# A change to a kernel

A Trainium2 kernel in Tile. Each change is traced through the code before it is run; then its result is given, and at the end why.

## The inputs

From the reference program:

~~~python
D_MODEL = 1024
BATCH = 1
SEQ = 512
DEPTH = 1
HG_HEADS = 4
HG_KEY_DIM = 128
HG_VAL_DIM = 128
HG_CHUNK = 64
HG_QK_W = HG_HEADS * HG_KEY_DIM
HG_V_W = HG_HEADS * HG_VAL_DIM
ATT_Q_HEADS = 8
ATT_KV_HEADS = 2
ATT_HEAD_DIM = 64
ATT_GROUP = ATT_Q_HEADS // ATT_KV_HEADS
ATT_Q_W = ATT_Q_HEADS * ATT_HEAD_DIM
ATT_KV_W = ATT_KV_HEADS * ATT_HEAD_DIM
WINDOW = 128
ATT_BLOCK = 128
ROPE_THETA = 500000.0
ROPE_DIM = ATT_HEAD_DIM // 4
N_EXPERTS = 32
TOP_K = 4
D_EXPERT = D_MODEL
SWIGLU_ALPHA = 1.702
SWIGLU_LIMIT = 7.0
MOE_BLOCK = 128
EPS = 1e-6
IN_WIDTHS = (HG_QK_W, HG_QK_W, HG_V_W, HG_V_W, ATT_Q_W, ATT_KV_W, ATT_KV_W, D_MODEL, D_MODEL)
IN_WIDTH = HG_QK_W * 2 + HG_V_W * 2 + ATT_Q_W + ATT_KV_W * 2 + D_MODEL * 2
kernel_name = 'hybrid_hgrn2_swa_sink_moe_adaln'
_drawn_inputs = setup_inputs
def setup_inputs(seed: int = 0) -> dict:
    key = jax.random.key(seed)
    ks = jax.random.split(key, 24)
    D = D_MODEL
    f32 = jnp.float32
    def dense(k, shape, fan_in, scale=1.0):
        return jax.random.normal(k, shape, f32) * (scale * fan_in ** -0.5)
    def gain(k, shape):
        return 1.0 + 0.02 * jax.random.normal(k, shape, f32)
    x = jax.random.normal(ks[0], (BATCH, SEQ, D), f32)
    c = jax.random.normal(ks[1], (BATCH, D), f32)
    positions = (jax.random.randint(ks[2], (BATCH, 1), 0, 4096, dtype=jnp.int32)
                 + jnp.arange(SEQ, dtype=jnp.int32)[None, :]).astype(jnp.int32)
    return {
        'x': x,
        'c': c,
        'positions': positions,
        'w_ada': dense(ks[3], (DEPTH, D, 6 * D), D, 0.5),
        'b_ada': 0.02 * jax.random.normal(ks[4], (DEPTH, 6 * D), f32),
        'norm1_gain': gain(ks[5], (DEPTH, D)),
        'w_in': dense(ks[6], (DEPTH, D, IN_WIDTH), D),
        'lower_bound_logits': 0.1 * jax.random.normal(ks[7], (DEPTH + 1, HG_QK_W), f32),
        'hg_norm_gain': gain(ks[8], (DEPTH, HG_VAL_DIM)),
        'w_hg_branch': dense(ks[9], (DEPTH, HG_V_W, D), HG_V_W),
        'q_norm_gain': gain(ks[10], (DEPTH, ATT_HEAD_DIM)),
        'k_norm_gain': gain(ks[11], (DEPTH, ATT_HEAD_DIM)),
        'attn_sinks': jax.random.normal(ks[12], (DEPTH, ATT_Q_HEADS), f32),
        'w_attn_branch': dense(ks[13], (DEPTH, ATT_Q_W, D), ATT_Q_W),
        'w_out': dense(ks[14], (DEPTH, D, D), D),
        'norm2_gain': gain(ks[15], (DEPTH, D)),
        'w_router': dense(ks[16], (DEPTH, D, N_EXPERTS), D),
        'b_router': 0.01 * jax.random.normal(ks[17], (DEPTH, N_EXPERTS), f32),
        'w_up': dense(ks[18], (DEPTH, N_EXPERTS, D, 2 * D_EXPERT), D),
        'b_up': 0.01 * jax.random.normal(ks[19], (DEPTH, N_EXPERTS, 2 * D_EXPERT), f32),
        'w_down': dense(ks[20], (DEPTH, N_EXPERTS, D_EXPERT, D), D_EXPERT),
        'b_down': 0.01 * jax.random.normal(ks[21], (DEPTH, N_EXPERTS, D), f32),
    }
def setup_inputs(seed=0):
    import zlib
    import numpy as np
    out = dict(_drawn_inputs(seed))
    spreads = {}
    factors = {'norm1_gain': 8.0,
     'lower_bound_logits': 8.0,
     'hg_norm_gain': 8.0,
     'q_norm_gain': 8.0,
     'k_norm_gain': 8.0,
     'attn_sinks': 64.0,
     'norm2_gain': 19.934,
     'b_router': 44.072,
     'b_up': 64.0,
     'b_down': 200.0}
    for name, (base, spread) in spreads.items():
        noise = np.random.default_rng([zlib.crc32(name.encode()), seed]).standard_normal(out[name].shape)
        drawn = base * np.exp(spread * noise) if base else spread * noise
        out[name] = __import__('jax').numpy.asarray(drawn.astype(out[name].dtype))
    for name, factor in factors.items():
        out[name] = (out[name] * factor).astype(out[name].dtype)
    return out
~~~

## The kernel

This version passes the check below. Parts that the changes do not touch are left out, as marked.

~~~python
import math
from collections import deque
from contextlib import ExitStack
import numpy as np
import concourse.bass as bass
import concourse.tile as tile
from concourse import mybir
from concourse.bass import ds
F32 = mybir.dt.float32
F16 = mybir.dt.float16
BF = mybir.dt.bfloat16
I32 = mybir.dt.int32
# ... lines 13 to 15 left out
OP = mybir.AluOpType
AX = mybir.AxisListType
PSUM = bass.MemoryType.PSUM
D = 1024
S = 512
NT = 4
KT = 8
H = 4
NE = 32
# ... lines 25 to 27 left out
SW = 2.0 ** 11
SH = 2.0 ** 5
SH2 = 2.0 ** 4
SACT = 2.0 ** 4
# ... lines 32 to 36 left out
def block_body(tc, x, c, positions, w_ada, b_ada, norm1_gain, w_in, lower_bound_logits, hg_norm_gain,
               w_hg_branch, q_norm_gain, k_norm_gain, attn_sinks, w_attn_branch, w_out, norm2_gain,
               w_router, b_router, w_up, b_up, w_down, b_down, out,
               C=96, NS=9, NH=4, NEX=NE, dbg=None):
    nc = tc.nc
    dbg = dbg or {}
    V, A, G, T, SP = nc.vector, nc.scalar, nc.gpsimd, nc.tensor, nc.sync
    x2 = x.rearrange("b s d -> (b s) d")
    out2 = out.rearrange("b s d -> (b s) d")
    wup = w_up.rearrange("l e k f -> (l e) k f")
    wdn = w_down.rearrange("l e f d -> (l e) f d")
    def rows(ap, n):
        return bass.AP(tensor=ap.tensor, offset=ap.offset, ap=[[128, n], [1, 128]])
    def bcast(ap, n, off=0):
        return bass.AP(tensor=ap.tensor, offset=ap.offset + off, ap=[[0, 128], [1, n]])
    top = ExitStack()
    with top:
        const = top.enter_context(tc.tile_pool(name="const", bufs=1))
        ring = top.enter_context(tc.tile_pool(name="ring", bufs=1))
        dram = top.enter_context(tc.tile_pool(name="dram", bufs=1, space=bass.MemoryType.DRAM))
        right = ExitStack()
        free_slots = deque(ring.tile([128, 2048], F32, name=f"slot{i}") for i in range(NS))
        pending = deque()
        ready = {}
        staged = [0, NS - NH, 0]
        def pump():
            while pending and len(free_slots) > staged[2] and staged[0] < staged[1]:
                key, fn = pending.popleft()
                t = free_slots.popleft()
                staged[0] += 1
                fn(t)
                ready[key] = t
        def queue(key, fn):
            pending.append((key, fn))
# ... lines 71 to 74 left out
        def hl_take():
            t = free_slots.popleft()
            return t, t.bitcast(F16)
# ... lines 78 to 80 left out
        def more_slots(pool, name, n, cap, reserve=0):
            staged[2] = reserve
            for i in range(n):
                free_slots.append(pool.tile([128, 2048], F32, name=f"{name}{i}"))
            staged[1] = cap
            pump()
        def dview(ap, off, dims):
            return bass.AP(tensor=ap.tensor, offset=ap.offset + off, ap=dims)
        def q_ada1(k):
            def fn(t):
                v = t.rearrange("p (k s f) -> p k s f", k=8, s=2)
                for s, col in ((0, 1024), (1, 0)):
                    SP.dma_start(v[:, :, s, :], dview(w_ada, col + 128 * k, [[6144, 128], [128 * 6144, 8], [1, 128]]))
            queue(("ada1", k), fn)
        def q_w0(j):
            queue(("w0", j), lambda t: SP.dma_start(
                t[:, :1536].rearrange("p (k f) -> p k f", k=2),
                dview(w_in, 256 * j * WIN_W + C_AQ, [[WIN_W, 128], [128 * WIN_W, 2], [1, 768]])))
        def q_win(c0):
            queue(("win", c0), lambda t: SP.dma_start(
                t.rearrange("p (k f) -> p k f", k=8),
                dview(w_in, c0, [[WIN_W, 128], [128 * WIN_W, 8], [1, 256]])))
        def q_ada2(q, j):
            queue(("ada2", q, j), lambda t: SP.dma_start(
                t.rearrange("p (k f) -> p k f", k=2),
                dview(w_ada, 256 * j * 6144 + 1024 * (2 + q), [[6144, 128], [128 * 6144, 2], [1, 1024]])))
        def q_br(name, ap, j):
            queue((name, j), lambda t: SP.dma_start(
                t.rearrange("p (k f) -> p k f", k=4),
                dview(ap, 512 * j, [[1024, 128], [128 * 1024, 4], [1, 512]])))
        def q_bra(j):
            def fn(t):
                v = t.rearrange("p (k f) -> p k f", k=4)
                for g in range(2):
                    SP.dma_start(v[64 * g:64 * g + 64], dview(
                        w_attn_branch, 256 * g * 1024 + 512 * j, [[1024, 64], [64 * 1024, 4], [1, 512]]))
            queue(("wa", j), fn)
        def q_wout(j):
            queue(("wo", j), lambda t: SP.dma_start(
# ... lines 120 to 129 stand in the diff
            queue(("bdn",), fn2)
        def q_up(e, k):
            queue(("up", e, k), lambda t: SP.dma_start(
                t, dview(w_up, (e * 1024 + 128 * k) * 2048, [[2048, 128], [1, 2048]])))
        def q_dn(e, j):
            queue(("dn", e, j), lambda t: SP.dma_start(
                t.rearrange("p (k f) -> p k f", k=2),
                dview(w_down, (e * 1024 + 256 * j) * 1024, [[1024, 128], [128 * 1024, 2], [1, 1024]])))
        for k, j in ((0, 0), (1, None), (2, 1), (3, None), (4, 2), (5, None), (6, 3), (7, None)):
# ... lines 139 to 146 left out
        for i, c0 in enumerate(win_order):
# ... lines 148 to 150 left out
            q_win(c0)
            for _ in range(ADA_AT.get(i, 0)):
                q_ada2(*a2.pop(0))
# ... lines 154 to 158 left out
        for e in range(NEX):
            if e + 1 < NEX:
# ... lines 161 to 166 left out
        pool0 = right.enter_context(tc.tile_pool(name="first", bufs=1, side="right"))
        xt = [pool0.tile([128, D], F32, name=f"xt{t}") for t in range(NT)]
# ... lines 169 to 174 left out
        posi = pool0.tile([4, 128], I32, name="posi")
        A.dma_start(posi, rows(positions, 4))
        for t in range(NT):
            SP.dma_start(xt[t], x2[128 * t:128 * t + 128, :])
        pump()
        jp = pool0.tile([128, 128], F32, name="jp")
        G.iota(jp, pattern=[[1, 128]], base=0, channel_multiplier=-1, allow_small_or_imprecise_dtypes=True)
        ident = const.tile([128, 128], F32, name="ident")
        V.tensor_scalar(ident, jp, 0.0, None, op0=OP.is_equal)
# ... lines 184 to 193 left out
        mod1 = const.tile([128, 2, KT], F32, name="mod1")
# ... lines 195 to 203 left out
        G.dma_start(qkg[:, 0, :], bcast(q_norm_gain, 64))
        G.dma_start(qkg[:, 8, :], bcast(k_norm_gain, 64))
        G.dma_start(sinks, bcast(attn_sinks, 8))
        G.dma_start(brow, bcast(b_router, NE))
# ... lines 208 to 212 left out
        T.transpose(b[:, :73], vec[:73, :], ident[:73, :73])
        V.tensor_copy(vt, b[:, :73])
        cT = vt[:, 56:64]
        A.activation(small[:, 0:8], cT, AF.Sigmoid)
        V.tensor_mul(cs, cT, small[:, 0:8])
        def rsqrt(dst, src, scale, tmp):
            V.tensor_scalar(src, src, scale, EPS, op0=OP.mult, op1=OP.add)
            V.tensor_scalar(dst.bitcast(I32), src.bitcast(I32), 1, None, op0=OP.arith_shift_right)
            V.tensor_scalar(dst.bitcast(I32), dst.bitcast(I32), -1.0, 1597463007.0, op0=OP.mult, op1=OP.add)
            V.tensor_scalar(src, src, -0.5, None, op0=OP.mult)
            for _ in range(3):
                if src.shape[-1] == 1:
                    V.tensor_scalar(tmp, dst, dst, src, op0=OP.mult, op1=OP.mult)
                else:
                    V.tensor_mul(tmp, dst, dst)
                    V.tensor_mul(tmp, tmp, src)
                V.scalar_tensor_tensor(dst, tmp, 1.5, dst, op0=OP.add, op1=OP.mult)
        sq = pool0.tile([128, D], F32, name="sqx")
        ssx = const.tile([128, 16], F32, name="ssx")
        sq2 = pool0.tile([128, D], F32, name="sqx2")
        for tp in range(2):
# ... lines 234 to 240 left out
            rsqrt(rx, ss, 1.0 / D, tx)
            for t in (2 * tp, 2 * tp + 1):
                if tp:
                    V.tensor_scalar(xt[t], xt[t], ssx[:, 4 + t:5 + t], None, op0=OP.mult)
                else:
                    A.activation(xt[t], xt[t], AF.Copy, scale=ssx[:, 4 + t:5 + t])
        hT = pa.tile([128, 2, KT, S], F16, name="hT")
        def ada1(k):
            st = ready.pop(("ada1", k))
            v = st.rearrange("p (k f) -> p k f", k=8)
            accs = []
            if NP1:
# ... lines 253 to 255 left out
                G.tensor_mul(pr, v[:, k0:, :], cs[:, k0:, None].to_broadcast([128, NP1, 256]))
# ... lines 257 to 280 left out
        def make_h(k, bk):
            hf = pool0.tile([128, S], F32, name="h32", bufs=2)
# ... lines 283 to 286 left out
        def split(key, n, view_in=None, view_hi=None, keep=False):
            st = ready.pop(key)
            slot, hl = hl_take()
            src = st[:, :n] if view_in is None else view_in(st)
            hi, lo = hl[:, :n], hl[:, 2048:2048 + n]
            if view_hi is not None:
                hi, lo = view_hi(hi), view_hi(lo)
# ... lines 294 to 368 left out
        V.tensor_tensor(mx, l0, l1, op=OP.max)
# ... lines 370 to 381 left out
        V.tensor_scalar(tri, jp, 0.0, None, op0=OP.is_gt)
        up_mask = pool0.tile([128, 128], F32, name="up_mask")
        V.tensor_scalar(up_mask, jp, 0.0, None, op0=OP.is_gt)
        ji = pool0.tile([128, 128], I32, name="ji")
        G.iota(ji, pattern=[[1, 128]], base=0, channel_multiplier=0)
        pi = pool0.tile([128, 1], I32, name="pi")
        G.iota(pi, pattern=[[0, 1]], base=0, channel_multiplier=1)
        lev_mask = {}
        pj = pool0.tile([128, 128], I32, name="pj")
        G.iota(pj, pattern=[[0, 128]], base=0, channel_multiplier=1)
        xr = pool0.tile([128, 128], I32, name="xr")
        V.tensor_tensor(xr, ji, pj, op=OP.bitwise_xor)
# ... lines 394 to 406 left out
        hg = right.enter_context(tc.tile_pool(name="hgrn", bufs=1, side="right", reuse_waits="tile"))
        hq = hg.tile([128, H, S], F32, name="hq")
        hk = hg.tile([128, H, S], F32, name="hk")
        hf = hg.tile([128, H, S], F32, name="hf")
        sw = ExitStack()
        swp = sw.enter_context(tc.tile_pool(name="swa", bufs=1, side="right", reuse_waits="tile"))
# ... lines 413 to 424 left out
        def mm_bank():
            return psm.tile([128, 512], F32, name="mm", bufs=4)
        def sd_bank():
            return psm.tile([128, 512], F32, name="sd", bufs=4)
        qT = swp.tile([128, 4, S], F32, name="qT")
        kT = swp.tile([128, S], F32, name="kT")
        def swa_gen():
            st = swp.tile([128, 3, NT, 10], F32, name="qst")
# ... lines 433 to 461 left out
            for n in range(NT):
# ... lines 463 to 465 left out
                for ip in range(2):
                    bs = [sd_bank(), sd_bank()]
                    for u in range(2):
                        for g in range(2):
                            T.matmul(bs[g][:, 256 * u:256 * u + w],
                                     lhsT=qT[64 * g:64 * g + 64, 2 * ip + u, 128 * n:128 * n + 128],
                                     rhs=kT[64 * g:64 * g + 64, k0:k0 + w], start=(u == 0), stop=True,
                                     skip_group_check=True)
# ... lines 474 to 481 left out
                st = swp.tile([128, 5, 8], F32, name="sst")
# ... lines 483 to 509 left out
                dst = yaT[:, :, :, 128 * n:128 * n + 128]
# ... lines 511 to 527 left out
        def hgrn_gen():
            for s in (0, 1, 2, 4, 8, 16, 32, 64):
                for hp in range(2):
# ... lines 531 to 534 left out
                    for cp in range(2):
                        bk = sd_bank()
                        for u in range(4):
                            cc, h = 2 * cp + u // 2, u % 2
                            sl = slice(128 * cc, 128 * cc + 128)
# ... lines 540 to 544 left out
                        for c1 in range(2):
                            dst = sT[:, 2 * cp + c1, h0:h0 + 2, :]
# ... lines 547 to 563 left out
        def hgrn_out():
            st = [hg2.tile([128, H, 128], F32, name=f"st{i}") for i in range(2)]
            for cc in range(NT):
                sl = slice(128 * cc, 128 * cc + 128)
                ob = sd_bank()
                for h in range(H):
# ... lines 570 to 572 left out
                    if cc:
                        T.matmul(o, lhsT=st[cc % 2][:, h], rhs=hq[:, h, sl], start=False, stop=True,
                                 skip_group_check=True)
                if cc < NT - 1:
                    sb = sd_bank()
                    for h in range(H):
                        T.matmul(sb[:, 128 * h:128 * h + 128], lhsT=kdT[:, cc, h, :],
                                 rhs=hv[:, cc, 128 * h:128 * h + 128], start=(h == 0), stop=True,
                                 skip_group_check=True)
# ... lines 582 to 591 left out
                nb = sd_bank()
# ... lines 593 to 628 left out
        def gemm_unit(key):
            c0 = key[1]
# ... lines 631 to 638 left out
            else:
                for half in range(2):
                    col = c0 + 128 * half
# ... lines 642 to 658 left out
        def ada2_gen():
            for q in range(4):
# ... lines 661 to 666 left out
                for j in range(4):
                    st = ready.pop(("ada2", q, j))
                    for k in (2 * j, 2 * j + 1):
                        src = st[:, 1024 * (k % 2):1024 * (k % 2) + 1024]
# ... lines 671 to 699 left out
        for y, _ in enumerate(main_gen(0, 8)):
            if y == SW_END:
                for _ in sg:
# ... lines 703 to 705 left out
                hg2 = sw.enter_context(tc.tile_pool(name="hgrn2", bufs=1, side="right", reuse_waits="tile"))
                sgl = hg2.tile([128, H, S], F32, name="sgl")
# ... lines 708 to 711 left out
            for _ in range(SW_AT.get(y, 0)):
                next(sg, None)
            for _ in range(HG_AT.get(y, 0)):
                next(hgen, None)
        for _ in hgen:
            pass
        weave(main_gen(8, 12), [(hout, 2), (ag, 1)])
        for _ in hout:
# ... lines 720 to 724 left out
        moe = top.enter_context(tc.tile_pool(name="moe", bufs=1, reuse_waits="tile"))
        h2 = moe.tile([128, 2, NT, D], F16, name="h2")
        g2row = moe.tile([128, D], F32, name="g2row")
        w2p = ExitStack()
        mtp = w2p.enter_context(tc.tile_pool(name="mtp", bufs=1, reuse_waits="tile"))
        mT = mtp.tile([128, 2, KT, S], F16, name="mT")
        rrow = mtp.tile([128, 3, D], F32, name="rrow")
        mrow = [rrow[:, 0], rrow[:, 1], rrow[:, 2], g2row]
        g1row, s2row, a2row, _ = mrow
        wr = mtp.tile([128, KT, NE], F32, name="wr")
        A.dma_start(wr, dview(w_router, 0, [[NE, 128], [128 * NE, KT], [1, NE]]))
        def branch(j):
            bh, ba = mm_bank(), mm_bank()
            for bk, key, act in ((bh, ("wh", j // 4), yhT), (ba, ("wa", j // 4), yaT)):
                hl = hlmap[key]
                for k in range(4):
                    for n, (pa, pw) in enumerate(PASSES):
                        o = 2048 * pw + 512 * k + 128 * (j % 4)
                        T.matmul(bk, lhsT=hl[:, o:o + 128], rhs=act[:, pa, k, :], start=(k == 0 and n == 0),
                                 stop=(k == 3 and n == 2))
            return bh, ba
        def merge(j, bh, ba):
# ... lines 747 to 750 left out
            us = SM / (SW * SYH)
            A.activation(mT[:, 0, j, :], s1, AF.Copy, scale=us)
            V.scalar_tensor_tensor(mT[:, 1, j, :], s1, us, mT[:, 0, j, :], op0=OP.mult, op1=OP.subtract)
        split(("wh", 0), 2048)
        split(("wa", 0), 2048)
        for j in range(4):
            bks = branch(j)
# ... lines 758 to 761 left out
            merge(j, *bks)
# ... lines 763 to 768 left out
        for j in range(4, 8):
# ... lines 770 to 774 left out
            bks = branch(j)
            merge(j, *bks)
        hl_done(("wh", 1))
        hl_done(("wa", 1))
        for _ in ag:
            pass
        for q in range(4):
            G.dma_start(mrow[q], mdram[q:q + 1, :].to_broadcast([128, D]))
# ... lines 783 to 786 left out
        more_slots(ringb, "slotb", NSB, NS + NSB, 1)
        wk = w2p.enter_context(tc.tile_pool(name="wk", bufs=1, reuse_waits="tile"))
        lg = wk.tile([128, NT, NE], F32, name="lg")
        def proj_out(t, c0, n):
            bks = [mm_bank() for _ in range(0, n, 512)]
            for k in range(KT):
                hl = hlmap[("wo", k // 2)]
                for m, (pa, pw) in enumerate(PASSES):
                    for u, bk in enumerate(bks):
                        w = min(n, 512)
                        o = 2048 * pw + 1024 * (k % 2) + c0 + 512 * u
                        T.matmul(bk[:, :w], lhsT=mT[:, pa, k, 128 * t:128 * t + 128], rhs=hl[:, o:o + w],
                                 start=(k == 0 and m == 0), stop=(k == KT - 1 and m == 2))
            return bks
        wrs = wk.tile([128, 2, KT, NE], F16, name="wrs")
        A.activation(wrs[:, 0], wr, AF.Copy, scale=SW)
        V.scalar_tensor_tensor(wrs[:, 1], wr, SW, wrs[:, 0], op0=OP.mult, op1=OP.subtract)
        rb = sd_bank()
        rc = sd_bank()
        s2c = wk.tile([128, KT], F32, name="s2c")
        for k in range(KT):
            T.matmul(rc[:, k:k + 1], lhsT=s2row[0:1, 128 * k:128 * k + 128], rhs=ones[0:1, 0:1],
                     start=(k == 0), stop=True, skip_group_check=True)
        V.tensor_copy(s2c, rc[:, :KT])
        for k in range(KT):
            T.matmul(rb[:, :NE], lhsT=s2c[:, k:k + 1].to_broadcast([128, 128]), rhs=wr[:, k, :],
                     start=(k == 0), stop=(k == KT - 1))
        V.scalar_tensor_tensor(brow, rb[:, :NE], 1.0 / SH2, brow, op0=OP.mult, op1=OP.add)
        iota_e = moe.tile([128, NE], F32, name="iota_e")
        G.iota(iota_e, pattern=[[1, NE]], base=0, channel_multiplier=0, allow_small_or_imprecise_dtypes=True)
        iota_c = moe.tile([128, 128], F32, name="iota_c")
        G.iota(iota_c, pattern=[[1, 128]], base=0, channel_multiplier=0, allow_small_or_imprecise_dtypes=True)
        tokn = wk.tile([128, NT], F32, name="tokn")
        G.iota(tokn, pattern=[[128, NT]], base=-1024, channel_multiplier=1, allow_small_or_imprecise_dtypes=True)
        aux = moe.tile([128, NT, NE, 3], F16, name="aux")
        V.tensor_copy(aux[:, :, :, 0], tokn[:, :, None].to_broadcast([128, NT, NE]))
        pos = moe.tile([128, NT, NE], F32, name="pos")
        tv = moe.tile([128, NT, 8], F32, name="tv")
        ti = wk.tile([128, NT, 8], U32, name="ti")
        tf = wk.tile([128, NT, 4], F32, name="tf")
        oh = moe.tile([128, NT, 4, NE], F32, name="oh")
# ... lines 828 to 834 stand in the diff
            x1s[t] = wk.tile([128, D], F32, name=f"x1_{t}")
            A.dma_start(x1s[t], x2[128 * t:128 * t + 128, :])
        def logits(t, pieces):
            x1 = x1s[t]
            xa = xas[t] = wk.tile([128, D], F32, name="xa", bufs=2)
            rs = rss[t] = wk.tile([128, 3 + len(pieces)], F32, name="rs", bufs=2)
            bl = sd_bank()
            for i, (c0, n) in enumerate(pieces):
                bks = proj_out(t, c0, n)
                w = min(n, 512)
                for u, bk in enumerate(bks):
                    sl = slice(c0 + 512 * u, c0 + 512 * u + w)
                    V.scalar_tensor_tensor(xa[:, sl], bk[:, :w], 1.0 / (SW * SM), g1row[:, sl], op0=OP.mult,
                                           op1=OP.mult)
                    V.tensor_add(x1[:, sl], x1[:, sl], xa[:, sl])
                    V.tensor_mul(xa[:, sl], x1[:, sl], a2row[:, sl])
                sqt = wk.tile([128, D], BF, name="sqt")
                A.activation(sqt[:, :n], x1[:, c0:c0 + n], AF.Square, accum_out=rs[:, 3 + i:4 + i])
                for u in range(len(bks)):
                    k0, nk = (c0 + 512 * u) // 128, w // 128
                    bt = sd_bank()
                    for k in range(nk):
                        T.transpose(bt[:, 128 * k:128 * k + 128], xa[:, 128 * (k0 + k):128 * (k0 + k) + 128], ident)
                    tt = wk.tile([128, 2, 4, 128], F16, name="xat", bufs=2)
                    tt0, tt1 = (tt[:, q, :nk].rearrange("p k n -> p (k n)") for q in range(2))
                    A.activation(tt0, bt[:, :w], AF.Copy)
                    V.tensor_sub(tt1, bt[:, :w], tt0)
                    for k in range(nk):
                        kk = k0 + k
                        for m, (pa_, pw) in enumerate(PASSES):
                            T.matmul(bl[:, :NE], lhsT=tt[:, pa_, k, :], rhs=wrs[:, pw, kk, :],
                                     start=(kk == 0 and m == 0), stop=(kk == KT - 1 and m == 2))
            for i in range(1, len(pieces)):
                V.tensor_add(rs[:, 3:4], rs[:, 3:4], rs[:, 3 + i:4 + i])
            rsqrt(rs[:, 1:2], rs[:, 3:4], 1.0 / D, rs[:, 2:3])
            V.tensor_scalar(rs[:, 2:3], rs[:, 1:2], 1.0 / (SH2 * SW), None, op0=OP.mult)
            V.scalar_tensor_tensor(lg[:, t, :], bl[:, :NE], rs[:, 2:3], brow, op0=OP.mult, op1=OP.add)
            G.dma_start(out2[128 * t:128 * t + 128, :], x1)
        def choose(t):
            V.max(tv[:, t, :], lg[:, t, :])
            V.max_index(ti[:, t, :], tv[:, t, :], lg[:, t, :])
            V.tensor_copy(tf[:, t, :], ti[:, t, 0:4])
            V.tensor_tensor(oh[:, t], iota_e[:, None, :].to_broadcast([128, 4, NE]),
                            tf[:, t, :, None].to_broadcast([128, 4, NE]), op=OP.is_equal)
            with nc.allow_low_precision("counts of zeros and ones"):
                V.tensor_reduce(Mb[:, t, :], oh[:, t].rearrange("p k e -> p e k"), axis=AX.X, op=OP.add)
            pb = sd_bank()
            for u in range(t + 1):
                T.matmul(pb[:, :NE], lhsT=(tri if u == t else onesb), rhs=Mb[:, u, :], start=(u == 0), stop=(u == t))
            V.scalar_tensor_tensor(pos[:, t, :], pb[:, :NE], 1.0, Mb[:, t, :], op0=OP.add, op1=OP.mult)
            V.tensor_scalar(pos[:, t, :], pos[:, t, :], -1.0, None, op0=OP.add)
        def make_h2(t):
            xa, rs = xas.pop(t), rss.pop(t)
            V.scalar_tensor_tensor(xa, xa, rs[:, 1:2], s2row, op0=OP.mult, op1=OP.add)
            A.activation(h2[:, 0, t, :], xa, AF.Copy)
            G.tensor_sub(h2[:, 1, t, :], xa, h2[:, 0, t, :])
        def gates(t):
            V.tensor_sub(gt[:, t], tv[:, t, 0:4], tv[:, t, 0:1].to_broadcast([128, 4]))
            A.activation(gt[:, t], gt[:, t], AF.Exp, accum_out=gs[:, t, 0:1])
# ... lines 894 to 921 stand in the diff
                  view_hi=lambda t: t.rearrange("p (g f) -> p g f", g=2))
        order = []
        for e in range(NEX + 1):
            if e < NEX:
                order += [("up", e, k) for k in range(8)]
            if e > 0:
                order += [("dn", e - 1, j) for j in range(4)]
        cut = [0]
        def ahead(i):
            while cut[0] < len(order) and cut[0] <= i + LOOK and free_slots:
# ... lines 932 to 938 stand in the diff
            for _ in range(PRE[t]):
                ahead(cut[0] - LOOK)
        bias_up()
        bias_dn()
        pre(0)
        for t in range(NT):
            logits(t, ((0, D),) if t < NT - 1 else LAST)
            pre(t + 1)
# ... lines 947 to 952 left out
        choose(NT - 1)
        make_h2(NT - 1)
        if "lg" in dbg:
            G.dma_start(dbg["lg"], lg)
            G.dma_start(dbg["h2"], h2)
        if "pos" in dbg:
            G.dma_start(dbg["pos"], pos)
            G.dma_start(dbg["aux"], aux)
# ... lines 961 to 967 stand in the diff
        def pick(sel, auxv):
            xg = moe.tile([128, 2, KT, C], F16, name="xg", bufs=2)
            gate = moe.tile([128, 4], F32, name="gate", bufs=4)
            idx = moe.tile([128, 1], I32, name="idx", bufs=4)
            for part in range(2):
                for u in range(2):
                    bk = pse.tile([128, 512], F32, name="gb", bufs=2)
                    for k in range(4):
                        kk = 4 * u + k
                        for t in range(NT):
                            T.matmul(bk[:, C * k:C * k + C], lhsT=h2[:, part, t, 128 * kk:128 * kk + 128],
                                     rhs=sel[:, t, :], start=(k == 0 and t == 0), stop=(t == NT - 1),
                                     skip_group_check=True)
                    if part == 1 and u == 1:
                        for t in range(NT):
                            T.matmul(bk[:C, 4 * C:4 * C + 3], lhsT=sel[:, t, :], rhs=auxv(t), start=False,
                                     stop=(t == NT - 1), skip_group_check=True)
                    A.activation(xg[:, part, 4 * u:4 * u + 4, :].rearrange("p k c -> p (k c)"), bk[:, :4 * C], AF.Copy)
                    if not (part and u):
# ... lines 987 to 993 stand in the diff
        def select(e):
# ... lines 995 to 1014 stand in the diff
            g = moe.tile([128, n], F32, name="sg_g", bufs=2)
# ... lines 1016 to 1039 stand in the diff
                    continue
# ... lines 1041 to 1056 stand in the diff
            for t in range(NT):
                T.matmul(cb[:, :NE], lhsT=onesb, rhs=Mb[:, t, :], start=(t == 0), stop=(t == NT - 1))
            cnt = moe.tile([128, NE], F32, name="cnt")
            V.tensor_copy(cnt, cb[:, :NE])
            nbk = moe.tile([128, NE], F32, name="nbk")
            V.tensor_scalar(nbk, cnt, float(C), None, op0=OP.is_gt)
            q = 2
            while C * q < S:
                V.scalar_tensor_tensor(nbk, cnt, float(C * q), nbk, op0=OP.is_gt, op1=OP.add)
# ... lines 1066 to 1069 left out
            V.tensor_tensor_scan(cum, one_e, nbk, 0.0, op0=OP.mult, op1=OP.add)
            nblk = moe.tile([128, 2], I32, name="nblk")
            V.tensor_copy(nblk[:, 0:1], cum[:, NE - 1:NE])
            cmpt = moe.tile([128, NB, NE], F32, name="y")
            V.tensor_tensor(cmpt, iota_c[:, :NB, None].to_broadcast([128, NB, NE]),
                            cum[:, None, :].to_broadcast([128, NB, NE]), op=OP.is_ge)
            eix = moe.tile([128, NB], F32, name="eix")
            V.tensor_reduce(eix, cmpt, axis=AX.X, op=OP.add)
            eixi = moe.tile([128, NB], I32, name="eixi")
# ... lines 1079 to 1081 left out
            V.tensor_sub(cum, cum, nbk)
            V.tensor_tensor(cmpt, iota_e[:, None, :].to_broadcast([128, NB, NE]),
                            eix[:, :, None].to_broadcast([128, NB, NE]), op=OP.is_equal)
            V.tensor_mul(cmpt, cmpt, cum[:, None, :].to_broadcast([128, NB, NE]))
            V.tensor_reduce(beg, cmpt, axis=AX.X, op=OP.add)
            V.tensor_sub(beg, iota_c[:, :NB], beg)
            V.tensor_scalar(beg, beg, 1.0, float(C), op0=OP.add, op1=OP.mult)
            return nblk, eix, eixi, beg
        def aux_of(e):
# ... lines 1091 to 1111 stand in the diff
                    if k in PICK_AT:
                        next(prep, None)
# ... lines 1114 to 1138 stand in the diff
            if e == 0:
                tables = overflow_table()
        nblk, eix, eixi, beg = tables
        nreg = nc.values_load(nblk[0:1, 0:1], min_val=0, max_val=NB - 1)
        with tc.For_i(0, nreg, 1) as it:
            er = nc.sync.value_load(eixi[0:1, ds(it, 1)], min_val=0, max_val=NE - 1)
            col = moe.tile([128, 2], F32, name="ovc")
            V.tensor_copy(col[:, 0:1], eix[:, ds(it, 1)])
            V.tensor_copy(col[:, 1:2], beg[:, ds(it, 1)])
            ohb = moe.tile([128, NE], F32, name="ovo")
            V.tensor_scalar(ohb, iota_c[:, :NE], col[:, 0:1], None, op0=OP.is_equal)
            pm = moe.tile([128, NT, NE], F32, name="ovm")
            V.tensor_mul(pm, pos, ohb[:, None, :].to_broadcast([128, NT, NE]))
            pse_ = moe.tile([128, NT], F32, name="ovp")
            V.tensor_reduce(pse_, pm, axis=AX.X, op=OP.add)
            V.tensor_scalar(pse_, pse_, col[:, 1:2], None, op0=OP.subtract)
            sel = moe.tile([128, NT, C], F16, name="sel", bufs=2)
            V.tensor_tensor(sel, iota_c[:, None, :C].to_broadcast([128, NT, C]),
                            pse_[:, :, None].to_broadcast([128, NT, C]), op=OP.is_equal)
            av3 = moe.tile([128, NT, 3], F16, name="ova")
            for q in range(3):
# ... lines 1160 to 1169 stand in the diff
                stt = free_slots[0]
                free_slots.rotate(-1)
                SP.dma_start(stt, wup[ds(er, 1)].rearrange("o k f -> (o k) f")[128 * k:128 * k + 128, :])
                slot, hl = hl_take()
                src = stt.rearrange("p (f g) -> p g f", g=2)
                hi, lo = (hl[:, :2048].rearrange("p (g f) -> p g f", g=2),
                          hl[:, 2048:].rearrange("p (g f) -> p g f", g=2))
                A.activation(hi, src, AF.Copy, scale=SW)
# ... lines 1178 to 1193 stand in the diff
                A.activation(hl[:, :2048], stt, AF.Copy, scale=SW)
                V.scalar_tensor_tensor(hl[:, 2048:], stt, SW, hl[:, :2048], op0=OP.mult, op1=OP.subtract)
                down_j(hl, j, act, act32)
                hl_give(slot)
            finish(gate, idx)
_INS = ['x', 'c', 'positions', 'w_ada', 'b_ada', 'norm1_gain', 'w_in', 'lower_bound_logits', 'hg_norm_gain',
        'w_hg_branch', 'q_norm_gain', 'k_norm_gain', 'attn_sinks', 'w_attn_branch', 'w_out', 'norm2_gain',
        'w_router', 'b_router', 'w_up', 'b_up', 'w_down', 'b_down']
# ... lines 1202 to 1207 stand in the diff
WLOOK = 1
NP1 = 3
PICK_AT = (2, 4, 5, 6, 7)
LAST = ((0, 512), (512, 256), (768, 256))
PRE = (3, 0, 0, 0, 0)
ADA_AT = {8: 2, 9: 2, 10: 2, 11: 2, 12: 2, 13: 2, 14: 2, 15: 2}
def kernel(**inputs):
    import concourse.bacc as _bacc
# ... lines 1216 to 1229 left out
~~~

## The check

Each version is built for the chip and then run in the instruction-level simulator with its race detector on. The run must end, and the outputs must be finite and agree with the reference within bounds. A version can fail by a data race, a semaphore race, a deadlock, NaN or inf, wrong values, a read of memory that it has not written, or a refusal by the build. The simulator fills memory that was never written with NaN and refuses most reads of bytes that still belong to an earlier tile. Tile gives a tile its slot at its first write; tiles of one tag take their slots in the order in which the code first writes them, while other ready work may be reordered; a deadlock over slots is found when the kernel is built.

## Change 1, to the kernel above

~~~diff
--- before.py
+++ after.py
@@ -120,10 +120,7 @@
                 t.rearrange("p (k f) -> p k f", k=2),
                 dview(w_out, 256 * j * 1024, [[1024, 128], [128 * 1024, 2], [1, 1024]])))
         def q_bias():
-            def fn(t):
-                for g in range(2):
-                    SP.dma_start(t[32 * g:32 * g + 32, :], dview(b_up, 0, [[2048, 32], [1, 2048]]))
-            queue(("bup",), fn)
+            queue(("bup",), lambda t: SP.dma_start(t[0:32, :], dview(b_up, 0, [[2048, 32], [1, 2048]])))
             def fn2(t):
                 for g in range(2):
                     SP.dma_start(t[32 * g:32 * g + 32, :1024], dview(b_down, 0, [[1024, 32], [1, 1024]]))
@@ -828,7 +825,7 @@
         Mb = moe.tile([128, NT, NE], BF, name="Mb")
         gt = moe.tile([128, NT, 4], F32, name="gt")
         gs = moe.tile([128, NT, 2], F32, name="gs")
-        ge = moe.tile([128, NT, NE], F32, name="ge")
+        ge = moe.tile([128, NT, 2, NE], F32, name="ge")
         GS = 1024.0
         x1s, xas, rss = {}, {}, {}
         for t in range(NT):
@@ -894,28 +891,26 @@
             V.reciprocal(gs[:, t, 1:2], gs[:, t, 0:1])
             V.tensor_scalar(gt[:, t], gt[:, t], gs[:, t, 1:2], GS, op0=OP.mult, op1=OP.mult)
             V.tensor_mul(oh[:, t], oh[:, t], gt[:, t, :, None].to_broadcast([128, 4, NE]))
-            V.tensor_reduce(ge[:, t, :], oh[:, t].rearrange("p k e -> p e k"), axis=AX.X, op=OP.add)
-            V.tensor_copy(aux[:, t, :, 1], ge[:, t, :])
-            V.tensor_sub(aux[:, t, :, 2], ge[:, t, :], aux[:, t, :, 1])
-        bu = moe.tile([64, 2048], F16, name="bu")
+            V.tensor_reduce(ge[:, t, 0], oh[:, t].rearrange("p k e -> p e k"), axis=AX.X, op=OP.add)
+            V.tensor_copy(aux[:, t, :, 1], ge[:, t, 0])
+            V.tensor_sub(aux[:, t, :, 2], ge[:, t, 0], aux[:, t, :, 1])
+            V.tensor_copy(ge[:, t, 1], ge[:, t, 0])
+        bu = moe.tile([128, NE, 16], F32, name="bu")
         bd = moe.tile([64, 1024], F16, name="bd")
-        pmod = moe.tile([64, 1], F32, name="pmod")
-        G.iota(pmod[0:32], pattern=[[0, 1]], base=0, channel_multiplier=1, allow_small_or_imprecise_dtypes=True)
-        G.iota(pmod[32:64], pattern=[[0, 1]], base=0, channel_multiplier=1, allow_small_or_imprecise_dtypes=True)
-        E64 = moe.tile([64, NE], F16, name="E64")
-        V.tensor_scalar(E64, iota_e[:64, :], pmod[:, 0:1], 32768.0, op0=OP.is_equal, op1=OP.mult)
-        SBD = SW * SACT / 32768.0
+        SU = SW * SH2
         def bias_up():
             st = ready.pop(("bup",))
-            src = st[:64, :].rearrange("p (f g) -> p g f", g=2)
-            dst = bu.rearrange("p (g f) -> p g f", g=2)
-            A.activation(dst, src, AF.Copy)
-            V.tensor_sub(dst[32:64], src[32:64], dst[32:64])
+            src = st[:32, :].rearrange("p (f g) -> p g f", g=2)
+            bk = sd_bank()
+            for m in range(16):
+                T.transpose(bk[:, 32 * m:32 * m + 32], src[:, m // 8, 128 * (m % 8):128 * (m % 8) + 128],
+                            ident[:32, :32])
+            A.activation(bu.rearrange("p e m -> p m e"), bk.rearrange("p (m e) -> p m e", m=16), AF.Copy, scale=SU)
             free(st)
         def bias_dn():
             st = ready.pop(("bdn",))
-            A.activation(bd, st[:64, :1024], AF.Copy, scale=SBD)
-            V.scalar_tensor_tensor(bd[32:64], st[32:64, :1024], SBD, bd[32:64], op0=OP.mult, op1=OP.subtract)
+            A.activation(bd, st[:64, :1024], AF.Copy)
+            V.tensor_sub(bd[32:64], st[32:64, :1024], bd[32:64])
             free(st)
         def split_up(e, k):
             split(("up", e, k), 2048, view_in=lambda t: t.rearrange("p (f g) -> p g f", g=2),
@@ -932,7 +927,7 @@
                 o = order[cut[0]]
                 if o[0] == "up":
                     split_up(o[1], o[2])
-                elif o[2] < 2:
+                elif o[2] < 3:
                     split(o, 2048)
                 cut[0] += 1
         def pre(t):
@@ -961,7 +956,7 @@
         w2p.close()
         psA.close()
         moe = top.enter_context(tc.tile_pool(name="moeb", bufs=1, reuse_waits="tile"))
-        more_slots(moe, "slotc", NSC, NS + NSB + NSC - NH)
+        more_slots(moe, "slotc", NSC, NS + NSB + NSC - NHX)
         pse = top.enter_context(tc.tile_pool(name="pse", bufs=1, space=PSUM, reuse_waits="tile"))
         pu = [pse.tile([128, 512], F32, name=f"pu{i}") for i in range(4)]
         pd = [pse.tile([128, 512], F32, name=f"pd{i}") for i in range(2)]
@@ -987,7 +982,7 @@
                         yield None
             a = bk[:C, 4 * C:4 * C + 3]
             V.tensor_scalar(idx[:C], a[:, 0:1], 1024.0, None, op0=OP.add)
-            gsc = 1.0 / (GS * SW * SACT)
+            gsc = 1.0 / (GS * SW * SACT * 1.702)
             V.tensor_scalar(gate[:C, 0:2], a[:, 1:3], gsc, None, op0=OP.mult)
             V.tensor_add(gate[:C, 2:3], gate[:C, 0:1], gate[:C, 1:2])
             yield xg, gate[:, 2:3], idx
@@ -995,20 +990,21 @@
             sel = moe.tile([128, NT, C], F16, name="sel", bufs=2)
             V.tensor_tensor(sel, iota_c[:, None, :C].to_broadcast([128, NT, C]),
                             pos[:, :, e:e + 1].to_broadcast([128, NT, C]), op=OP.is_equal)
-            eb = moe.tile([64, C], F16, name="ebc", bufs=4)
-            V.tensor_copy(eb, E64[:, e:e + 1].to_broadcast([64, C]))
-            return sel, eb
-        def up_bias(eb):
-            for f in range(16):
-                T.matmul(pu[f // 4][:, C * (f % 4):C * (f % 4) + C], lhsT=bu[:, 128 * f:128 * f + 128], rhs=eb,
-                         start=False, stop=True, skip_group_check=True)
+            return sel
+        def open_banks():
+            z = moe.tile([128, 512], F16, name="sg_g", bufs=2)
+            V.memset(z, 0.0)
+            for i in range(4):
+                T.matmul(pu[i], lhsT=z[:, :128], rhs=z, start=True, stop=True)
+        def up_bias(b, i):
+            A.activation(pu[i][:, :4 * C].rearrange("p (m c) -> p m c", m=4),
+                         b[:, 4 * i:4 * i + 4, None].to_broadcast([128, 4, C]), AF.Copy)
         def up_k(hl, k, xg):
             for f in range(16):
                 o = pu[f // 4][:, C * (f % 4):C * (f % 4) + C]
                 for n, (pa_, pw) in enumerate(PASSES):
                     T.matmul(o, lhsT=hl[:, 2048 * pw + 128 * f:2048 * pw + 128 * f + 128], rhs=xg[:, pa_, k, :],
-                             start=(k == 0 and f % 4 == 0 and n == 0), stop=False, skip_group_check=True)
-        SU = SW * SH2
+                             start=False, stop=(k == KT - 1 and n == 2), skip_group_check=True)
         def swiglu(hf, act, act32):
             n = 4 * C
             gl, li = pu[hf][:, :n], pu[2 + hf][:, :n]
@@ -1016,24 +1012,20 @@
             s = moe.tile([128, n], F32, name="sg_s", bufs=2)
             l = act32.rearrange("p k c -> p (k c)") if hf else moe.tile([128, n], F32, name="sg_l", bufs=2)
             V.tensor_scalar(g, gl, 1.0 / SU, 7.0, op0=OP.mult, op1=OP.min)
-            A.activation(s, g, AF.Sigmoid, scale=1.702)
+            A.activation(s, g, AF.Silu, scale=1.702)
             V.tensor_scalar(l, li, -7.0 * SU, 7.0 * SU, op0=OP.max, op1=OP.min)
-            V.scalar_tensor_tensor(l, l, SU, g, op0=OP.add, op1=OP.mult)
-            V.tensor_mul(l, l, s)
-            if hf == 0:
-                hi, lo = (act[:, q].rearrange("p k c -> p (k c)") for q in range(2))
-                A.activation(hi, l, AF.Copy, scale=SACT / SU)
-                V.scalar_tensor_tensor(lo, l, SACT / SU, hi, op0=OP.mult, op1=OP.subtract)
+            V.scalar_tensor_tensor(l, l, SU, s, op0=OP.add, op1=OP.mult)
+            nb = 2 if hf else 4
+            hi, lo = (act[:, q, 4 * hf:4 * hf + nb].rearrange("p k c -> p (k c)") for q in range(2))
+            A.activation(hi, l[:, :nb * C], AF.Copy, scale=SACT / SU)
+            V.scalar_tensor_tensor(lo, l[:, :nb * C], SACT / SU, hi, op0=OP.mult, op1=OP.subtract)
         def new_act():
-            return (moe.tile([128, 2, 4, C], F16, name="act", bufs=2),
+            return (moe.tile([128, 2, 6, C], F16, name="act", bufs=2),
                     moe.tile([128, 4, C], F32, name="act32", bufs=2))
-        def down_bias(eb):
-            for u in range(2):
-                T.matmul(pd[u][:C, :], lhsT=eb, rhs=bd[:, 512 * u:512 * u + 512], start=True, stop=False)
         def down_j(w, j, act, act32):
             for k in (2 * j, 2 * j + 1):
                 o = 1024 * (k % 2)
-                if k >= 4:
+                if k >= 6:
                     for u in range(2):
                         T.matmul(pd[u][:C, :], lhsT=act32[:, k - 4, :], rhs=w[:, o + 512 * u:o + 512 * u + 512],
                                  start=False, stop=(k == KT - 1))
@@ -1041,16 +1033,32 @@
                 for n, (pa_, pw) in enumerate(PASSES):
                     for u in range(2):
                         c0 = 2048 * pw + o + 512 * u
-                        T.matmul(pd[u][:C, :], lhsT=act[:, pa_, k, :], rhs=w[:, c0:c0 + 512], start=False,
-                                 stop=False)
+                        T.matmul(pd[u][:C, :], lhsT=act[:, pa_, k, :], rhs=w[:, c0:c0 + 512],
+                                 start=(k == 0 and n == 0), stop=False)
+        def add_out(y, idx, n):
+            G.indirect_dma_start(out=out2, out_offset=bass.IndirectOffsetOnAxis(ap=idx[:n, :1], axis=0),
+                                 in_=y[:n, :], in_offset=None, bounds_check=S - 1, oob_is_err=False,
+                                 compute_op=OP.add)
+        def bias_rows(t):
+            T.transpose(pd[1][:64, :128], ge[:, t].rearrange("p u e -> p (u e)"), ident)
+            gT = moe.tile([64, 2, 128], F16, name="gT")
+            A.activation(gT[:, 0], pd[1][:64, :128], AF.Copy)
+            V.tensor_sub(gT[:32, 1], pd[1][:32, :128], gT[:32, 0])
+            y = moe.tile([128, D], F32, name="y")
+            for u in range(2):
+                sl = slice(512 * u, 512 * u + 512)
+                T.matmul(pd[u], lhsT=gT[:, 0], rhs=bd[:, sl], start=True, stop=False)
+                T.matmul(pd[u], lhsT=gT[:32, 1], rhs=bd[:32, sl], start=False, stop=True)
+                V.scalar_tensor_tensor(y[:, sl], pd[u], 1.0 / GS, g2row[:, sl], op0=OP.mult, op1=OP.mult)
+            idx = moe.tile([128, 1], I32, name="idx", bufs=4)
+            G.iota(idx, pattern=[[0, 1]], base=128 * t, channel_multiplier=1)
+            add_out(y, idx, 128)
         def finish(gate, idx):
             y = moe.tile([128, D], F32, name="y")
             for u in range(2):
                 sl = slice(512 * u, 512 * u + 512)
                 V.scalar_tensor_tensor(y[:C, sl], pd[u][:C, :], gate[:C], g2row[:C, sl], op0=OP.mult, op1=OP.mult)
-            G.indirect_dma_start(out=out2, out_offset=bass.IndirectOffsetOnAxis(ap=idx[:C, :1], axis=0),
-                                 in_=y[:C, :], in_offset=None, bounds_check=S - 1, oob_is_err=False,
-                                 compute_op=OP.add)
+            add_out(y, idx, C)
         NB = 32
         def overflow_table():
             cb = pse.tile([128, 512], F32, name="gb", bufs=2)
@@ -1091,21 +1099,24 @@
             return lambda t: aux[:, t, e, :]
         state, acts = {}, {}
         def prepare(e):
-            sel, eb = select(e)
+            sel = select(e)
             yield
             for r in pick(sel, aux_of(e)):
                 if r is not None:
-                    state[e] = r + (eb,)
+                    state[e] = r
                 yield
+        open_banks()
         first = prepare(0)
         next(first)
         gates(NT - 1)
         for _ in first:
             pass
+        for b in range(4):
+            up_bias(bu[:, 0], b)
         i = 0
         for e in range(NEX + 1):
             if e < NEX:
-                xg, gate, idx, eb = state[e]
+                xg, gate, idx = state[e]
                 prep = prepare(e + 1) if e + 1 < NEX else iter(())
                 for k in range(8):
                     ahead(i)
@@ -1114,25 +1125,30 @@
                     up_k(hlmap[("up", e, k)], k, xg)
                     hl_done(("up", e, k))
                     i += 1
-                up_bias(eb)
+                    if e < NT and k == 3:
+                        bias_rows(e)
             if e < NEX:
                 for _ in prep:
                     pass
                 acts[e] = new_act()
                 for hf_ in range(2):
                     swiglu(hf_, *acts[e])
+            if e == 0:
+                for b in range(4):
+                    up_bias(bu[:, 1], b)
             if e > 0:
-                _, gate, idx, eb = state.pop(e - 1)
-                down_bias(eb)
+                _, gate, idx = state.pop(e - 1)
                 for j in range(4):
                     ahead(i)
                     key = ("dn", e - 1, j)
-                    if j >= 2:
+                    if j >= 3:
                         down_j(ready[key], j, *acts[e - 1])
                         free(ready.pop(key))
                     else:
                         down_j(hlmap[key], j, *acts[e - 1])
                         hl_done(key)
+                    if e < NEX - 1:
+                        up_bias(bu[:, e + 1], j)
                     i += 1
                 finish(gate, idx)
                 acts.pop(e - 1)
@@ -1160,10 +1176,12 @@
                 V.tensor_mul(pm, aux[:, :, :, q], ohb[:, None, :].to_broadcast([128, NT, NE]))
                 V.tensor_reduce(pse_, pm, axis=AX.X, op=OP.add)
                 V.tensor_copy(av3[:, :, q], pse_)
-            e1h = moe.tile([64, 1], F16, name="ove")
-            V.tensor_scalar(e1h, pmod, col[:64, 0:1], 32768.0, op0=OP.is_equal, op1=OP.mult)
-            eb = moe.tile([64, C], F16, name="ebc", bufs=4)
-            V.tensor_copy(eb, e1h.to_broadcast([64, C]))
+            pb = moe.tile([128, 16, NE], F32, name="y")
+            be = moe.tile([128, 16], F32, name="ove")
+            V.tensor_mul(pb, bu.rearrange("p e m -> p m e"), ohb[:, None, :].to_broadcast([128, 16, NE]))
+            V.tensor_reduce(be, pb, axis=AX.X, op=OP.add)
+            for b in range(4):
+                up_bias(be, b)
             xg, gate, idx = list(pick(sel, lambda t: av3[:, t, :]))[-1]
             act, act32 = new_act()
             for k in range(8):
@@ -1178,16 +1196,14 @@
                 V.scalar_tensor_tensor(lo, src, SW, hi, op0=OP.mult, op1=OP.subtract)
                 up_k(hl, k, xg)
                 hl_give(slot)
-            up_bias(eb)
             for hf_ in range(2):
                 swiglu(hf_, act, act32)
-            down_bias(eb)
             for j in range(4):
                 stt = free_slots[0]
                 free_slots.rotate(-1)
                 SP.dma_start(stt.rearrange("p (k f) -> p k f", k=2),
                              wdn[ds(er, 1)].rearrange("o (j k p) f -> p (o j) k f", j=4, k=2)[:, j])
-                if j >= 2:
+                if j >= 3:
                     down_j(stt, j, act, act32)
                     continue
                 slot, hl = hl_take()
@@ -1202,6 +1218,7 @@
 _OUTS = [((1, 512, 1024), 'float32')]
 NSB, NSC = 5, 4
 LOOK = 6
+NHX = 6
 SW_AT = {0: 1, 1: 2, 2: 2, 3: 4, 4: 3, 5: 3, 6: 3, 7: 3, 8: 3, 9: 3, 10: 3, 11: 3}
 HG_AT = {8: 1, 9: 1, 10: 1, 11: 1, 12: 1, 13: 1, 14: 1, 15: 1}
 SW_END = 12
~~~

### Trace

**Step 1. The diff in order.**
- `q_bias`: `("bup",)` loads partitions 0..31 only.
- `ge` becomes [128, NT, 2, NE]; `gates` writes the sum to `[t, 0]` and a copy to `[t, 1]`.
- `bu` becomes [128, NE, 16] F32, filled by 16 PE transposes through one `sd` bank. `pmod`, `E64` and `SBD` go, and `bd` is unscaled.
- `ahead` and the down loops split j = 0..2 and keep only j = 3 raw.
- The staging cap uses `NHX` = 6.
- `gsc` is divided by 1.702; `swiglu` uses Silu.
- `select` drops `eb`. `open_banks` (tag `sg_g`) is new, `up_bias` is an ACT write into `pu`, and `up_k` never starts a group.
- `act` holds 6 k-blocks, `down_j` starts the `pd` groups, and `down_bias` goes.
- `bias_rows(t)` is new: `pd`, `gT`, tags `y` and `idx`, and a scatter-add to `out2`.
- The main loop and the overflow loop are adapted.

**Step 2. Bias layout.** `src` views row e as (g, f). Transpose m takes `src[:, m // 8, 128 * (m % 8):...]`, 32 partitions by 128, into `bk[:, 32*m:32*m+32]`. All 16 fill 512 fp32 columns, exactly one bank. Each may clear the bank's bits, but none accumulates, so the data stays. The copy gives `bu[p, e, m]` = SU * b_up[e, 2*(128*(m%8)+p) + m//8]. The old column block f = m was g = f//8 too, and 32768 = 2^11 * 2^4 = SU. Bank `pu[m // 4]`, columns C*(m%4), agrees with `b[:, 4 * i:4 * i + 4, None]`. Only `st[:32]` is read, and those rows are loaded.

**Step 3. Do the written bits in `pu` let a seed survive?** The Trainium skill's PSUM page says ScalarE writes leave the bits alone, and a matmul without the first flag adds where the bit is set and overwrites where clear. Its warning is that any nonzero seed is unsafe unless the bits are known to be set. `T.matmul(pu[i], lhsT=z[:, :128], rhs=z, start=True, stop=True)` writes 128 partitions by 512 columns, so every bit of the four banks is set. Later writers of `pu` are `up_k` with `start=False` and ACT. `pu` (4), `pd` (2) and `gb` (2) make eight separate banks, so no other `start=True` reaches these bits. `z` is memset over all 512 columns before use. The known-bits condition is met.

**Step 4. Which seed does each expert get?** Before the loop: `bu[:, 0]`. At e = 0, after `swiglu`: `bu[:, 1]`. At e = 1, j = 0..3: `bu[:, 2]` into `pu[0..3]`. At e = 15: `bu[:, 16]`. At e = 30 (30 < 31): `bu[:, 31]`. At e = 31 and 32: none. Each seed is issued after `swiglu(e)` reads the banks and before `up_k` of e+1. These are ordinary tile accesses, so the RAW and WAR waits are generated. Overflow trips reseed with `be` before `up_k`; `ohb` selects one expert, and the reduction over NE gives [128, 16]. One seed per use.

**Step 5. SwiGLU scale.** Silu(1.702 g) = 1.702 * g * sigmoid(1.702 g), and `l` is multiplied by `s` alone. The factor 1.702 passes linearly through the down product and `gsc` removes it. The largest F16 value is about 7 * 8 * 1.702 * 16 = 1525, well inside F16. Silu is among ScalarE's listed functions. The bias no longer passes through this gate, so it needs no 1.702.

**Step 6. Down blocks.** For hf = 1, `nb = 2` fills `act[:, q, 4:6]` from `l[:, :2*C]`. k = 6, 7 use `act32[:, 2]` and `[:, 3]`, where `l` put them. The split path scales by SACT * SW = 2^15 and the raw path by SU = 2^15, which are equal. The start at k = 0, n = 0 comes once for each u, and stop at k = 7. j = 2 now finds a split tile in `hlmap`, and overflow splits it too.

**Step 7. Can slots run out with one more split per expert?** There are 9 + 5 + 4 = 18 slots, of which at most 12 are staged under the new cap, so about six serve splits. LOOK = 6 may want seven. `ahead` stops at an empty `free_slots`, with items i..i+5 held; `hl_done` for i returns one and the next `ahead` splits i+6. If `cut` equalled i, no split tile would be held and six slots would be free, so item i is always split before `hlmap` is read. The raw j = 3 is taken from `ready`, whether or not `cut` has passed it. The bodies of `free` and `hl_done` are left out.

**Step 8. `bias_rows`.** The transpose of [128, 64] puts gates in rows 0..31 and a copy in 32..63. `gT[:, 0]` (64 rows) times `bd` gives hi*(bhi + blo); `gT[:32, 1]` times `bd[:32]` gives the lo*hi term. Only the written rows of `gT` are read. The factor 1/GS undoes the gate scale, and `g2row` applies as in `finish`. The transpose in `pd[1]` is read by ACT and DVE before the u = 1 start. The call at k == 3 falls after `finish` of e-2 and before the down of e-1, so no `pd` accumulation is open. t = 0..3 covers 512 tokens once each, overflow tokens included, and `finish` no longer carries any bias. `gates(NT - 1)` precedes `bias_rows(3)`.

**Step 9. Is the extra `idx` tile a slot deadlock?** First writes run idx0, b0, idx1, b1, idx2 with four slots. At idx2, b0 has only its DMA from e = 0 left to finish, so a slot comes free. If the slot of idx0 were demanded instead, `finish(0)` needs acts 0 and its down products, neither of which needs idx2, and ready work may move ahead. At idx3, b1 and idx0 are likewise finished. Tag `y` with one buffer is used strictly in turn: `bias_rows`, `cmpt`, `finish`, and in the overflow loop `pb`, then `finish`. No cycle appears.

**Step 10. DRAM ordering.** The DMA page warns that accumulating DMAs to the same bytes lose additions unless the earlier semaphore is awaited. `add_out` names the same `out2` tensor on every call, so Tile's tracked accesses supply that wait, against the earlier plain writes of `x1` too. Within one bias DMA, rows 128*t + p are unique.

**Step 11. Space and legality.** `moe`: -2048 (`bu`), +512 (`ge`), less `pmod` and `E64`. `moeb`: +1536 (`act`), -768 (`ebc`), +512 (`gT`), about +64 (`ove`). The sum is slightly negative. `z` (1024 B) fits `sg_g` (1536 B), and `pb` (2048 B) fits `y` (4096 B). Each DVE instruction has at most one PSUM input, GpSimd touches none, and PSUM writes by ACT are fp32.

**Step 12. Weighing.** No fault was found. The riskiest new access is the nonzero ACT seed in `pu` under `start=False` matmuls; the full-bank `start=True` matmul in `open_banks` closes it. What remains open is the unseen slot helpers and the simulator's handling of Silu. The version is expected to pass.

Verdict before the run: it passes the check (chance of passing: 80 in 100).

### Result

The version passed the check. It also gave the right result on a Trainium2 chip.

## Why change 1 passed

A near version was refused by the build:

~~~text
ValueError: Not enough space for pool "mtp" with 29 kb per partition, max_allocated=0 in MemoryType.SB. There was 27.78125 kb per partition left
  Pool allocated at kernel.py:726
  line 1244, in kernel: block_body(tc, *args)
  line 53, in block_body: with top:
~~~

From that version to this one (the hunks that bear on the fault; 8 others are left out):

~~~diff
--- before.py
+++ after.py
@@ -830,5 +830,5 @@
         x1s, xas, rss = {}, {}, {}
         for t in range(NT):
-            x1s[t] = (moe if t == NT - 1 else wk).tile([128, D], F32, name=f"x1_{t}")
+            x1s[t] = wk.tile([128, D], F32, name=f"x1_{t}")
             A.dma_start(x1s[t], x2[128 * t:128 * t + 128, :])
         def logits(t, pieces):
@@ -840,5 +840,4 @@
                 bks = proj_out(t, c0, n)
                 w = min(n, 512)
-                rows_ = bias_rows(t - 1, [mm_bank(), mm_bank()]) if t and i == 0 else None
                 for u, bk in enumerate(bks):
                     sl = slice(c0 + 512 * u, c0 + 512 * u + w)
@@ -847,6 +846,4 @@
                     V.tensor_add(x1[:, sl], x1[:, sl], xa[:, sl])
                     V.tensor_mul(xa[:, sl], x1[:, sl], a2row[:, sl])
-                if rows_:
-                    add_rows(t - 1, rows_)
                 sqt = wk.tile([128, D], BF, name="sqt")
                 A.activation(sqt[:, :n], x1[:, c0:c0 + n], AF.Square, accum_out=rs[:, 3 + i:4 + i])
@@ -915,21 +913,4 @@
             V.tensor_sub(bd[32:64], st[32:64, :1024], bd[32:64])
             free(st)
-        def bias_rows(t, bks):
-            bk = bks[1]
-            T.transpose(bk[:64, :128], ge[:, t].rearrange("p u e -> p (u e)"), ident)
-            gT = moe.tile([64, 2, 128], F16, name="gT", bufs=2)
-            A.activation(gT[:, 0], bk[:64, :128], AF.Copy)
-            V.tensor_sub(gT[:32, 1], bk[:32, :128], gT[:32, 0])
-            for u in range(2):
-                T.matmul(bks[u], lhsT=gT[:, 0], rhs=bd[:, 512 * u:512 * u + 512], start=True, stop=False)
-                T.matmul(bks[u], lhsT=gT[:32, 1], rhs=bd[:32, 512 * u:512 * u + 512], start=False, stop=True)
-            return bks
-        def add_rows(t, bks):
-            for u in range(2):
-                sl = slice(512 * u, 512 * u + 512)
-                br = moe.tile([128, 512], F32, name="br")
-                V.scalar_tensor_tensor(br, bks[u], 1.0 / GS, g2row[:, sl], op0=OP.mult, op1=OP.mult)
-                V.tensor_add(x1s[t][:, sl], x1s[t][:, sl], br)
-            G.dma_start(out2[128 * t:128 * t + 128, :], x1s[t])
         def split_up(e, k):
             split(("up", e, k), 2048, view_in=lambda t: t.rearrange("p (f g) -> p g f", g=2),
@@ -1056,4 +1036,22 @@
                         T.matmul(pd[u][:C, :], lhsT=act[:, pa_, k, :], rhs=w[:, c0:c0 + 512],
                                  start=(k == 0 and n == 0), stop=False)
+        def add_out(y, idx, n):
+            G.indirect_dma_start(out=out2, out_offset=bass.IndirectOffsetOnAxis(ap=idx[:n, :1], axis=0),
+                                 in_=y[:n, :], in_offset=None, bounds_check=S - 1, oob_is_err=False,
+                                 compute_op=OP.add)
+        def bias_rows(t):
+            T.transpose(pd[1][:64, :128], ge[:, t].rearrange("p u e -> p (u e)"), ident)
+            gT = moe.tile([64, 2, 128], F16, name="gT")
+            A.activation(gT[:, 0], pd[1][:64, :128], AF.Copy)
+            V.tensor_sub(gT[:32, 1], pd[1][:32, :128], gT[:32, 0])
+            y = moe.tile([128, D], F32, name="y")
+            for u in range(2):
+                sl = slice(512 * u, 512 * u + 512)
+                T.matmul(pd[u], lhsT=gT[:, 0], rhs=bd[:, sl], start=True, stop=False)
+                T.matmul(pd[u], lhsT=gT[:32, 1], rhs=bd[:32, sl], start=False, stop=True)
+                V.scalar_tensor_tensor(y[:, sl], pd[u], 1.0 / GS, g2row[:, sl], op0=OP.mult, op1=OP.mult)
+            idx = moe.tile([128, 1], I32, name="idx", bufs=4)
+            G.iota(idx, pattern=[[0, 1]], base=128 * t, channel_multiplier=1)
+            add_out(y, idx, 128)
         def finish(gate, idx):
             y = moe.tile([128, D], F32, name="y")
@@ -1130,6 +1126,6 @@
                     hl_done(("up", e, k))
                     i += 1
-                    if e == 0 and k == 3:
-                        add_rows(NT - 1, bias_rows(NT - 1, pd))
+                    if e < NT and k == 3:
+                        bias_rows(e)
             if e < NEX:
                 for _ in prep:
~~~

It could most easily have broken on SBUF space and on the nonzero bias seeds in `pu`.

**Space (near version's message).** `mtp` holds `mT` 16384 B, `rrow` 12288 B and `wr` 1024 B: 29696 B, the 29 kb named. `moe` is allocated before it. The near version called `bias_rows` and `add_rows` inside `logits`, before `moe` is rebound to `"moeb"`. So `gT` (2 x 512 B) and `br` (2048 B) fell into the first pool, and `(moe if t == NT - 1 else wk)` put `x1_3` (4096 B) there too: 7168 B more, against a shortfall of 1.21875 kb (1248 B). Here `x1s[t] = wk.tile(...)` puts `x1_3` in `wk`, and `if e < NT and k == 3:` calls `bias_rows` only after the rebinding, so `gT` lies in `moeb` and the product reuses tag `y`. About 34.78 kb would likely be left. The rule is the message's: a pool must fit what is left. That the name `moe` means a different pool at the later call comes from the code.

**Seeds.** The Trainium skill's PSUM page says ScalarE writes do not change the written bits. `T.matmul(pu[i], lhsT=z[:, :128], rhs=z, start=True, stop=True)` sets them across each bank, and `up_k` never clears them.

The trace in hindsight. The forecast was right. Step 3 decided the arithmetic and step 11 the space: `moe` shrinks by 2048 B for `bu`, grows by 512 B for `ge`, and `gT` is counted in `moeb`, which is the point the near version got wrong.



Step 7 rests on the left-out `free` and `hl_done`; step 9's idea of which `idx` slot is taken and step 10's wait on `out2` rest on the builder. The pass settles slot supply, the `idx` order, the `out2` ordering and the use of Silu; the right result on the chip supports the seed and Silu there too.

To carry over. When a helper that allocates tiles is moved across a line that rebinds its pool's name, add up in bytes which pool each tile now falls in, and what that leaves for pools opened later. When a ScalarE write seeds a PSUM sum, find the matmul that sets the written bits over every seeded column.
